# A change to a kernel

A Trainium2 kernel in Tile. Each change is traced through the code before it is run; then its result is given, and at the end why.

## The inputs

From the reference program:

~~~python
D_MODEL = 1024
BATCH = 1
SEQ = 256
DEPTH = 2
N_A_LAYERS = DEPTH // 2
N_B_LAYERS = DEPTH - N_A_LAYERS
CHUNK = 128
A_EXPAND = 2
A_WIDTH = A_EXPAND * D_MODEL
A_GROUPS = 16
A_GROUP_DIM = A_WIDTH // A_GROUPS
HEAD_DIM = 64
N_Q_HEADS = D_MODEL // HEAD_DIM
N_KV_HEADS = max(1, N_Q_HEADS // 8)
Q_PER_KV = N_Q_HEADS // N_KV_HEADS
B_WIDTH = N_Q_HEADS * HEAD_DIM
KV_WIDTH = N_KV_HEADS * HEAD_DIM
WINDOW = 128
ROPE_THETA = 10000.0
EPS = 1e-5
DEPTH_2 = 1
N_HEADS_NA = 8
N_HEADS_DIL = 8
D_NA = N_HEADS_NA * HEAD_DIM
D_DIL = N_HEADS_DIL * HEAD_DIM
D_MIX = D_NA + D_DIL
GRID_W = 64
NA_ROWS_MAX = 8
NA_COLS = 16
DIL_CONFIGS = ((128, 1), (512, 4), (2048, 16))
Q_BLOCK = 128
PEER_HEADS = 8
PEER_NKEYS = 128
PEER_N = PEER_NKEYS * PEER_NKEYS
PEER_DKEY = 256
PEER_TOPK = 16
PEER_TOKEN_BLOCK = 128
EPS_2 = 1e-6
_drawn_inputs = setup_inputs
def setup_inputs(seed=0):
    out = dict(first_inputs(seed))
    for name, value in second_inputs(seed + 1).items():
        if name != "x":
            out[name + "_2"] = value
    return out
def setup_inputs(seed=0):
    import zlib
    import numpy as np
    out = dict(_drawn_inputs(seed))
    spreads = {}
    factors = {'a_norm_g': 2.884,
     'a_ln_g': 7.664,
     'a_ln_b': 7.675,
     'a_bs': 3.901,
     'kv_norm_g': 5.844,
     'b_kv': 2.689,
     'b_norm_g': 5.599,
     'b_bq': 6.683,
     'b_sinks': 2.951,
     'norm1_g_2': 3.843,
     'na_rpb_2': 2.723,
     'out_norm_na_g_2': 60.495,
     'out_norm_dil_g_2': 57.524,
     'final_g_2': 22.632,
     'norm2_g_2': 15.012}
    for name, (base, spread) in spreads.items():
        noise = np.random.default_rng([zlib.crc32(name.encode()), seed]).standard_normal(out[name].shape)
        drawn = base * np.exp(spread * noise) if base else spread * noise
        out[name] = __import__('jax').numpy.asarray(drawn.astype(out[name].dtype))
    for name, factor in factors.items():
        out[name] = (out[name] * factor).astype(out[name].dtype)
    return out
~~~

## The kernel

This version passes the check below. Parts that the changes do not touch are left out, as marked.

~~~python
import math
from contextlib import ExitStack
import numpy as np
import concourse.bass as bass
import concourse.tile as tile
from concourse import mybir
from concourse._compat import with_exitstack
from concourse.masks import make_identity
import concourse._compat as _compat
def _warn_once_fixed(msg, *args, **kwargs):
    pass
_compat.warn_once_per_call_stack = _warn_once_fixed
_compat.log.warn_once_per_call_stack = _warn_once_fixed
try:
    import concourse.bass as _b
    _b.log.warn_once_per_call_stack = _warn_once_fixed
except Exception:
    pass
F32 = mybir.dt.float32
BF16 = mybir.dt.bfloat16
F32R = mybir.dt.float32r
I32 = mybir.dt.int32
U32 = mybir.dt.uint32
AF = mybir.ActivationFunctionType
OP = mybir.AluOpType
AX = mybir.AxisListType
PSUM = bass.MemoryType.PSUM
DRAM = bass.MemoryType.DRAM
P = 128
S = 256
D = 1024
NT = 2
EPS_A = 1e-5
EPS_B = 1e-6
RT_D = 1.0 / 32.0
BIG = 1e30
V_AN, V_KVN, V_BN, V_OG, V_C, V_BS, NV = 0, 8, 16, 24, 32, 40, 56
class Model:
    def __init__(self, ctx, tc, a, out):
        self.ctx, self.tc, self.nc, self.a, self.out = ctx, tc, tc.nc, a, out
        nc = self.nc
        self.C = ctx.enter_context(tc.tile_pool(name="const", bufs=1))
        self.SM = ctx.enter_context(tc.tile_pool(name="small", bufs=2))
        self.ST = ctx.enter_context(tc.tile_pool(name="stream", bufs=1))
        self.HP = ctx.enter_context(tc.tile_pool(name="hT", bufs=1))
        self.PP = ctx.enter_context(tc.tile_pool(name="psum", bufs=4, space=PSUM))
        self.DR = ctx.enter_context(tc.tile_pool(name="dram", bufs=1, space=DRAM))
# ... lines 48 to 58 left out
    POOL_B = 14
# ... lines 60 to 62 left out
    WARM = (11, 8, 4, 4)
    ENG_D = 15
    ENG_BO, ENG_C, ENG_CO = (15, 15), (15, 15, 15, 15, 15, 15), (15, 15)
    WQ_A, WQ_B = 4, 8
    def plan(self, units):
        self.units = units
        self.loaded = 0
        self.split_to = 0
        self.taken = 0
        self.raws, self.pairs = {}, {}
        new = lambda pool, j: tuple(pool.tile([P, 1024], F32R, name=f"{x}{j}") for x in ("hi", "lo"))
        self.free = [(new(self.ST, j), "") for j in range(self.HB)]
        self.free += [(new(self.ST2, j), "deep") for j in range(self.HB, self.HB + self.HB2)]
        self.held = {}
        self.frozen, self.later = False, []
    def more_pairs(self, pool, n):
        for j in range(n):
            pair = tuple(pool.tile([P, 1024], F32R, name=f"{x}x{j}") for x in ("hi", "lo"))
            self.free.append((pair, "once"))
    def load_to(self, n):
        while self.loaded < min(n, len(self.units)):
            src, na = self.units[self.loaded][:2]
            raw = self.ST.tile([P, 1024], F32, name="raw", tag="raw", bufs=self.RB)
            self.nc.sync.dma_start(raw.rearrange("p (a b) -> p a b", a=na), src)
            self.raws[self.loaded] = raw
            self.loaded += 1
    def pair_for(self, i):
        if i == len(self.units) - 1:
            return tuple(self.PV.tile([P, 1024], F32R, name=n, tag=n, bufs=1) for n in ("hi", "lo")), "once"
        for j, (pair, kind) in enumerate(self.free):
            if kind != "deep" or self.units[i][4]:
                return self.free.pop(j)
        return None
    def split_upto(self, n):
        nc = self.nc
        while self.split_to < min(n, len(self.units)) and not self.frozen:
# ... lines 99 to 106 left out
            raw = self.raws.pop(i)
            e = nc.gpsimd if eng == "pool" else nc.vector
            if scale is None:
                nc.scalar.activation(hi, raw, AF.Copy)
# ... lines 111 to 121 left out
    def ahead(self, base):
        for i in sorted(self.held):
            if i < base:
                pair, kind = self.held.pop(i)
                if kind != "once":
                    self.free.append((pair, kind))
        self.split_upto(len(self.units) - (0 if base >= len(self.units) - self.HB - 1 else 1))
    def thaw(self):
        for f in self.later:
            f()
        self.frozen, self.later = False, []
        self.ahead(0)
    def next_unit(self):
        i = self.taken
        self.taken += 1
        self.ahead(i)
        return self.pairs.pop(i)
    def take(self, n):
        i = self.taken
        self.taken += n
        self.ahead(i)
        assert self.split_to >= i + n
        return [self.pairs.pop(i + j) for j in range(n)], lambda j: self.ahead(i + j + 1)
    def defer(self, n, fn):
        self.due.append((self.clock + n, fn))
# ... lines 147 to 165 left out
    def drain_bg(self):
        while self.bg:
            assert self.bg[0]() is not False
            self.bg.pop(0)
    def drain_due(self):
        due, self.due = sorted(self.due, key=lambda q: q[0]), []
        for _, f in due:
            f()
    def warm(self, n):
        ps = self.o_tile()
        for _ in range(n):
            self.nc.tensor.matmul(ps[:, :384], self.spin[:, :P], self.spin, start=True, stop=True)
    def constants(self):
        nc, C, a = self.nc, self.C, self.a
        self.spin = C.tile([P, 384], BF16, name="spin")
        nc.vector.memset(self.spin, 1.0)
        self.warm(self.WARM[0])
        self.vec = C.tile([P, NV], F32, name="vec")
# ... lines 184 to 190 left out
        self.ident = C.tile([P, P], F32, name="ident")
        make_identity(nc, self.ident)
        self.ones = C.tile([P, P], F32R, name="ones")
        nc.vector.memset(self.ones.bitcast(F32), 1.0)
        self.mhalf = C.tile([P, 4], F32, name="mhalf")
        nc.gpsimd.memset(self.mhalf, -0.5)
        self.iota = C.tile([P, P], F32, name="iota")
        nc.gpsimd.iota(self.iota, pattern=[[1, P]], base=0, channel_multiplier=0,
                       allow_small_or_imprecise_dtypes=True)
    def rows(self, pool, name, n, tag=None):
        t = pool.tile([P, n], F32, name=name, tag=tag or name)
        src = self.a[name]
        self.nc.gpsimd.dma_start(t, bass.AP(tensor=src.tensor, offset=src.offset, ap=[[0, P], [1, n]]))
        return t
    def rstd(self, ss, n, eps):
        nc = self.nc
        m = ss.shape[1]
        v = self.SM.tile([P, m], F32, name="rs_v", tag=f"rs_v{m}")
        nc.gpsimd.tensor_scalar(v, ss, 1.0 / n, eps, op0=OP.mult, op1=OP.add)
        r = self.SM.tile([P, m], F32, name="rs_r", tag=f"rs_r{m}", bufs=4)
        nc.gpsimd.tensor_tensor(r, v, self.mhalf[:, :m], op=OP.pow)
        return r
    def rstd_of(self, s0, s1, eps):
        nc = self.nc
        m = s0.shape[1]
        v = self.SM.tile([P, m], F32, name="rs_v", tag=f"rs_v{m}")
        nc.vector.scalar_tensor_tensor(v, s0, eps, s1, op0=OP.add, op1=OP.add)
        r = self.SM.tile([P, m], F32, name="rs_r", tag=f"rs_r{m}", bufs=4)
        nc.gpsimd.tensor_tensor(r, v, self.mhalf[:, :m], op=OP.pow)
        return r
    def rstd2(self, s2, eps1, eps2):
        nc = self.nc
        m = self.SM.tile([P, 2], F32, name="rs_m", tag="rs_m")
        nc.vector.scalar_tensor_tensor(m[:, 0:1], s2[:, 0, 0:1], eps1, s2[:, 1, 0:1], op0=OP.add, op1=OP.add)
        nc.vector.tensor_tensor(m[:, 1:2], s2[:, 0, 1:2], s2[:, 1, 1:2], op=OP.add)
        nc.vector.scalar_tensor_tensor(m[:, 1:2], m[:, 0:1], eps2, m[:, 1:2], op0=OP.mult, op1=OP.add)
        r = self.SM.tile([P, 2], F32, name="rs_r12", tag="rs_r12", bufs=4)
        nc.gpsimd.tensor_tensor(r, m, self.mhalf[:, :2], op=OP.pow)
        return r[:, 0:1], r[:, 1:2]
    def sumsq(self, src, out_col, scale=1.0):
        nc = self.nc
        junk = self.SM.tile([P, src.shape[1]], BF16, name="junk", tag="junk", bufs=1)
        nc.scalar.activation(junk, src, AF.Square, scale=scale, accum_out=out_col)
    def transposes(self, src, kts, dst, scale=None, src_k0=0, bank=None):
        nc = self.nc
        hi, lo = dst
        def turn(k):
            ps = (bank or self.tr_tile)().rearrange("p (a b) -> p a b", a=2)
            for j in range(2):
                for t in range(NT):
                    kk = k + j - src_k0
                    nc.tensor.transpose(ps[:, j, t * P:(t + 1) * P], src[:, t, kk * P:(kk + 1) * P], self.ident)
            return ps
        if scale is None:
            for k in kts[::2]:
                ps = turn(k)
                nc.scalar.activation(hi[:, k:k + 2], ps, AF.Copy)
                nc.vector.tensor_tensor(lo[:, k:k + 2], ps, hi[:, k:k + 2].bitcast(F32), op=OP.subtract)
            return
        for k0 in kts[::4]:
            both = [(k, turn(k)) for k in (k0, k0 + 2)]
            for j in range(2):
                for k, ps in both:
                    sc = scale[:, k + j:k + j + 1]
                    nc.scalar.activation(hi[:, k + j], ps[:, j], AF.Copy, scale=sc)
                    nc.vector.scalar_tensor_tensor(lo[:, k + j], ps[:, j], sc, hi[:, k + j].bitcast(F32),
                                                   op0=OP.mult, op1=OP.subtract)
    def transposes_tok(self, src, t, dst):
        nc = self.nc
        hi, lo = dst
        ts = slice(t * P, (t + 1) * P)
        for g in range(2):
            ps = self.tr_tile()
            for j in range(4):
                k = 4 * g + j
                nc.tensor.transpose(ps[:, j * P:(j + 1) * P], src[:, k * P:(k + 1) * P], self.ident)
            gs, pv = slice(4 * g, 4 * g + 4), ps.rearrange("p (k t) -> p k t", k=4)
            nc.scalar.activation(hi[:, gs, ts], pv, AF.Copy)
            nc.vector.tensor_tensor(lo[:, gs, ts], pv, hi[:, gs, ts].bitcast(F32), op=OP.subtract)
    def modulate(self, dst, r, shift):
        for n in range(2):
            ns = slice(n * 512, (n + 1) * 512)
            self.nc.vector.scalar_tensor_tensor(dst[:, ns], dst[:, ns], r, shift[:, ns], op0=OP.mult, op1=OP.add)
    def mm3(self, out, l, r, start, stop, shared=False):
        nc = self.nc
        nc.tensor.matmul(out, l[0], r[0], start=start, stop=False, skip_group_check=shared)
        nc.tensor.matmul(out, l[0], r[1], start=False, stop=False, skip_group_check=shared)
        nc.tensor.matmul(out, l[1], r[0], start=False, stop=stop, skip_group_check=shared)
    def mm_tile(self):
        return self.PP.tile([P, 512], F32, name="mm", tag="mm")
    def tr_tile(self):
        return self.PP.tile([P, 512], F32, name="tr", tag="tr", bufs=3)
    def o_tile(self):
        return self.PP.tile([P, 512], F32, name="o", tag="o", bufs=1)
    def gemm(self, hT, k0=0, nk=8, width=512, ps=None, first=True, last=True, per=2):
        ps = ps or [self.mm_tile() for _ in range(NT)]
# ... lines 287 to 297 left out
    def gemm_by_tile(self, hT, parts, first, after, hold=False):
# ... lines 299 to 322 left out
    def wunits(self, w, col, k0=0, nk=8, per=2, width=512, scale=None, eng="dve"):
        res = []
        for u in range(nk // per):
            r0 = (k0 + u * per) * P
            res.append((w[r0:r0 + per * P, col:col + width].rearrange("(k p) n -> p k n", p=P), per,
                        None if scale is None else scale + k0 + u * per,
                        eng if isinstance(eng, str) else ("pool", "dve")[eng >> u & 1], True))
        return res
    def u_eng(self, b):
        return "pool" if b < self.POOL_B else "dve"
# ... lines 333 to 365 left out
    def ada_plan(self, silu=True):
        nc = self.nc
        self.silu_c = self.C.tile([P, 8], F32, name="silu_c")
        nc.scalar.activation(self.silu_c, self.vec[:, V_C:V_C + 8], AF.Silu)
        self.mods = {}
    def ada_pieces(self, pieces, tile, gtiles, pair=None):
# ... lines 372 to 374 left out
        def load(pc, k):
            raw[pc, k] = tile("ada", 2)
            nc.gpsimd.dma_start(raw[pc, k], a["ada_w"][k * P:(k + 1) * P, pc * 1024:(pc + 1) * 1024])
        def step(i):
            pc, k = seq[i]
            row = lambda n: bass.AP(tensor=a[n].tensor, offset=a[n].offset + (pc * D if n == "ada_b" else 0),
                                    ap=[[0, P], [1, D]])
            if k == 0:
                load(pc, 0)
                if pc in (1, 4):
                    nc.gpsimd.dma_start(gtiles[pc], row("norm1_g" if pc == 1 else "norm2_g"))
            if k == 5 and pc not in (2, 4):
                bias[pc] = tile("ada_b", 1) if pc == 5 else gtiles[2 if pc < 2 else 4]
                nc.gpsimd.dma_start(bias[pc], row("ada_b"))
            if k < 7:
                load(pc, k + 1)
# ... lines 391 to 399 left out
        def finish(pc):
            hi = lo = None
            if pair:
                hi, lo = pair()
                nc.scalar.activation(hi, acc[pc], AF.Copy)
                nc.gpsimd.tensor_tensor(lo, acc[pc], hi.bitcast(F32), op=OP.subtract)
            if pc not in bias:
                bias[pc] = tile("ada_acc", 1) if pair else tile("ada", 2)
                src = a["ada_b"]
                nc.gpsimd.dma_start(bias[pc], bass.AP(tensor=src.tensor, offset=src.offset + pc * D, ap=[[0, P], [1, D]]))
            self.defer(self.ADA_L if pair or pc == 4 else 0, lambda: product(pc, hi, lo, bias.pop(pc)))
        def product(pc, hi, lo, bias):
# ... lines 412 to 428 left out
    def block_a(self):
        nc, a = self.nc, self.a
        ctx = ExitStack()
        PA = ctx.enter_context(self.tc.tile_pool(name="pa", bufs=1))
        h, hT = self.h, self.hT
        self.load_to(self.RB)
        wsT = PA.tile([P, 16, P], F32, name="wsT")
        ln_g = PA.tile([P, 2048], F32, name="a_ln_g")
        ln_b = PA.tile([P, 2048], F32, name="a_ln_b")
        def late_loads():
            for t, n in ((ln_g, "a_ln_g"), (ln_b, "a_ln_b")):
                nc.gpsimd.dma_start(t, bass.AP(tensor=a[n].tensor, offset=a[n].offset, ap=[[0, P], [1, 2048]]))
            nc.gpsimd.dma_start(wsT, a["wsT"])
            nc.gpsimd.affine_select(wsT, wsT, pattern=[[0, 16], [1, P]], compare_op=OP.is_ge, fill=0.0,
                                    base=0, channel_multiplier=-1)
        self.defer(4, late_loads)
        self.ada_plan()
        tile = lambda n, b, t=F32: PA.tile([P, 1024], t, name=n, tag=n, bufs=b)
        pair = lambda: (tile("ada", 2, F32R), tile("ada", 2, F32R))
        self.gt = [self.G12.tile([P, D], F32, name=f"mod{i}") for i in range(3)]
        self.ada_units = self.ada_pieces((0, 1, 2), tile, dict(enumerate(self.gt)), pair)
        self.defer(8, lambda: setattr(self, "ada_rate", 0.5))
        self.transposes(h, list(range(self.T0)), hT, scale=self.vec[:, V_AN:V_AN + 8])
        self.warm(self.WARM[1])
        self.split_upto(1)
        self.transposes(h, list(range(self.T0, 8)), hT, scale=self.vec[:, V_AN:V_AN + 8])
        ss = self.SM.tile([P, NT], F32, name="ss", tag="ss")
        rsd = {}
        def stats_x():
            for t in range(NT):
                self.sumsq(h[:, t], ss[:, t:t + 1])
            rsd[0] = self.rstd(ss, D, EPS_A)
        self.defer(2, stats_x)
        v = PA.tile([P, NT, 2048], F32, name="v")
        stats = PA.tile([P, NT, 4, 6], F32, name="stats")
# ... lines 464 to 470 left out
        mv = PA.tile([P, NT, 2], F32, name="mv")
# ... lines 472 to 474 left out
        nmr = PA.tile([P, NT], F32, name="nmr")
        nc.vector.scalar_tensor_tensor(nmr, mv[:, :, 0], -1.0, lr, op0=OP.mult, op1=OP.mult)
        def ln_apply(c):
            cs = slice(c * 512, (c + 1) * 512)
            for t in range(NT):
                nc.scalar.activation(v[:, t, cs], v[:, t, cs], AF.Identity, scale=lr[:, t:t + 1], bias=nmr[:, t:t + 1])
            nc.vector.tensor_tensor(v[:, :, cs], v[:, :, cs], ln_g[:, None, cs].to_broadcast([P, NT, 512]), op=OP.mult)
            nc.vector.tensor_tensor(v[:, :, cs], v[:, :, cs], ln_b[:, None, cs].to_broadcast([P, NT, 512]), op=OP.add)
        ug = PA.tile([P, NT, 2048], F32, name="ug")
        yT = (PA.tile([P, 16, S], F32R, name="yThi"), PA.tile([P, 16, S], F32R, name="yTlo"))
# ... lines 485 to 487 left out
                g0 = c * 4 + g2 * 2
                ps = self.tr_tile()
                for j in range(2):
                    g = g0 + j
                    nc.tensor.matmul(ps[:, j * S:(j + 1) * S].rearrange("p (t d) -> p t d", t=NT), wsT[:, g, :],
                                     v[:, :, g * P:(g + 1) * P], start=True, stop=True)
                for j in range(2):
                    g = g0 + j
                    gs = slice(g * P, (g + 1) * P)
                    nc.vector.scalar_tensor_tensor(
                        ug[:, :, gs], ps[:, j * S:(j + 1) * S].rearrange("p (t d) -> p t d", t=NT), bs[:, g:g + 1],
                        ug[:, :, gs], op0=OP.add, op1=OP.mult)
        for c in range(4):
            self.defer(2, lambda c=c: ln_apply(c))
            ps = self.gemm(hT)
            sg = PA.tile([P, NT, 512], F32, name="sg", tag="sg", bufs=2)
            for t in range(NT):
                nc.scalar.activation(sg[:, t], ps[t], AF.Silu, scale=rs[:, t:t + 1])
            ps = self.gemm(hT)
            for t in range(NT):
                nc.vector.scalar_tensor_tensor(ug[:, t, c * 512:(c + 1) * 512], ps[t], rs[:, t:t + 1], sg[:, t],
                                               op0=OP.mult, op1=OP.mult)
            self.defer(1, lambda c=c: spatial(c))
            self.defer(3, lambda c=c: self.transposes(ug, list(range(4 * c, 4 * c + 4)), yT))
        self.ssb = self.SM.tile([P, 2, NT], F32, name="ssb", tag="ssb", bufs=1)
        for n in range(2):
            ps = self.gemm(yT, nk=16)
            for t in range(NT):
                ns = slice(n * 512, (n + 1) * 512)
                nc.vector.tensor_tensor(h[:, t, ns], h[:, t, ns], ps[t], op=OP.add)
                self.sumsq(h[:, t, ns], self.ssb[:, n, t:t + 1], RT_D)
            self.defer(1 + n, lambda n=n: self.transposes(h, list(range(4 * n, 4 * n + 4)), hT))
        assert not self.ada_units
        ctx.close()
    def attn(self, pool, items, qT, kT, v, bias, sink, osink, ready=lambda: True):
        nc = self.nc
        st = {}
        def score(i):
            tt, heads, kt = items[i]
            nk = len(kt) * P
            ps = self.tr_tile()
            pe = pool.tile([P, 512], F32, name="pe", tag="pe", bufs=3)
            key = "sum", tt, heads[0] // 8
            if key not in st:
                st[key] = pool.tile([P, 2, 8], F32, name="den", tag="den", bufs=3)
                st["min", key] = self.SM.tile([P, 8], F32, name="nm", tag="nm", bufs=3), []
            sm, (nm, seen) = st[key], st["min", key]
            for j, hd in enumerate(heads):
                js = slice(j * nk, (j + 1) * nk)
                nc.tensor.matmul(ps[:, js], qT(hd)[:, tt * P:(tt + 1) * P], kT(hd)[:, kt[0] * P:kt[0] * P + nk],
                                 start=True, stop=True)
            for j, hd in enumerate(heads):
                js = slice(j * nk, (j + 1) * nk)
                s = pool.tile([P, nk], F32, name="sc", tag="sc", bufs=4)
                nc.vector.tensor_tensor_reduce(s, ps[:, js], bias(hd, tt), scale=1.0,
                                               scalar=sink[:, hd:hd + 1] if sink is not None else BIG,
                                               op0=OP.add, op1=OP.min, accum_out=nm[:, hd % 8:hd % 8 + 1])
                nc.scalar.activation(pe[:, js], s, AF.Exp, scale=-1.0, bias=nm[:, hd % 8:hd % 8 + 1],
                                     accum_out=sm[:, 0, hd % 8:hd % 8 + 1])
                seen.append(hd)
            if sink is not None and len(seen) == 8:
                g0 = heads[0] // 8 * 8
                nc.vector.tensor_tensor(sm[:, 1], nm, sink[:, g0:g0 + 8], op=OP.subtract)
                nc.scalar.activation(sm[:, 1], sm[:, 1], AF.Exp)
            st[i] = pe
        def tr(i):
            tt, heads, kt = items[i]
            n = len(kt)
            ps = self.tr_tile()
            pe = st.pop(i)
            m = len(heads) * n
            for q in range(m):
                nc.tensor.transpose(ps[:, q * P:(q + 1) * P], pe[:, q * P:(q + 1) * P], self.ident)
            pT = pool.tile([P, 512], F32, name="pT", tag="pT", bufs=2)
            if i % 2:
                nc.vector.tensor_copy(pT[:, :m * P], ps[:, :m * P])
            else:
                nc.scalar.activation(pT[:, :m * P], ps[:, :m * P], AF.Copy)
            st[i] = pT
        def ov(i):
            tt, heads, kt = items[i]
            pT = st.pop(i)
            grp = heads[0] // 8
            if ("o", tt, grp) not in st:
                st["o", tt, grp] = self.o_tile()
            o = st["o", tt, grp]
            for j, hd in enumerate(heads):
                for q, kk in enumerate(kt):
                    c = j * len(kt) + q
                    nc.tensor.matmul(o[:, (hd % 8) * 64:(hd % 8 + 1) * 64], pT[:, c * P:(c + 1) * P], v(hd, kk),
                                     start=q == 0, stop=q == len(kt) - 1)
            if heads[-1] % 8 == 7:
                osink(tt, grp, st.pop(("o", tt, grp)), st.pop(("sum", tt, grp)))
        n = len(items)
        for i in range(n + 3):
            if i < n:
                self.bg.append(lambda i=i: score(i))
            if 0 <= i - 2 < n:
                self.bg.append(lambda i=i: tr(i - 2))
            if 0 <= i - 3 < n:
                self.bg.append(lambda i=i: ov(i - 3) if ready() else False)
    def block_b(self):
        nc, a = self.nc, self.a
        ctx = ExitStack()
        PB = ctx.enter_context(self.tc.tile_pool(name="pb", bufs=1))
        h, hT = self.h, self.hT
        rs = self.rstd_of(self.ssb[:, 0], self.ssb[:, 1], EPS_A)
        sub = ExitStack()
        AT = sub.enter_context(self.tc.tile_pool(name="ab", bufs=1))
        r1 = AT.tile([P, 512], F32, name="r1")
        r2 = AT.tile([P, 512], F32, name="r2")
        b_bq = self.rows(PB, "b_bq", 1024)
        b_kv = self.rows(PB, "b_kv", 256)
        rope = PB.tile([P, NT, 128], F32, name="rope")
        nc.gpsimd.dma_start(rope, a["rope"].rearrange("(t p) d -> p t d", p=P))
        nsink = self.rows(PB, "b_sinks", 16)
        mask = PB.tile([P, S], F32, name="mask")
        nc.gpsimd.memset(mask, 0.0)
        nc.gpsimd.affine_select(mask[:, :P], mask[:, :P], pattern=[[1, P]], compare_op=OP.is_gt, fill=BIG,
                                base=0, channel_multiplier=-1)
        nc.gpsimd.affine_select(mask[:, P:], mask[:, P:], pattern=[[-1, P]], compare_op=OP.is_ge, fill=BIG,
                                base=0, channel_multiplier=1)
        self.bias_tables(AT)
        fng = self.rows(PB, "final_norm_g", 1024)
        self.defer(5, lambda: nc.vector.tensor_scalar(nsink, nsink, -1.0, None, op0=OP.mult))
        q = PB.tile([P, NT, 1024], F32, name="q")
        qT = PB.tile([P, 8, S], F32, name="qT")
        kv = PB.tile([P, NT, 256], F32, name="kv")
        kd = PB.tile([P, NT, 2, 2, 64], F32, name="kd")
        kT = PB.tile([P, 2, S], F32, name="kT")
        def rotate(src, t, nh, dsts):
            w = nh * 64
            x = src.rearrange("p (h d) -> p h d", d=64)
            u1, u2 = r1[:, :w].rearrange("p (h d) -> p h d", d=64), r2[:, :w].rearrange("p (h d) -> p h d", d=64)
            cos, sin = rope[:, t, :64], rope[:, t, 64:]
            nc.vector.tensor_tensor(u1, x, cos[:, None, :].to_broadcast([P, nh, 64]), op=OP.mult)
            nc.vector.tensor_tensor(u2[:, :, :32], x[:, :, 32:], sin[:, None, :32].to_broadcast([P, nh, 32]), op=OP.mult)
            nc.vector.tensor_tensor(u2[:, :, 32:], x[:, :, :32], sin[:, None, 32:].to_broadcast([P, nh, 32]), op=OP.mult)
            for d in dsts:
                nc.vector.tensor_tensor(d, u1, u2, op=OP.add)
        def q_evac(c, ps):
            cs = slice(c * 512, (c + 1) * 512)
            for t in range(NT):
                nc.vector.scalar_tensor_tensor(q[:, t, cs], ps[t], rs[:, t:t + 1], b_bq[:, cs], op0=OP.mult, op1=OP.add)
        def q_rot(c):
            cs = slice(c * 512, (c + 1) * 512)
            for t in range(NT):
                rotate(q[:, t, cs], t, 8, [q[:, t, cs].rearrange("p (h d) -> p h d", d=64)])
        def q_tr(c):
            for k in range(4 * c, 4 * c + 4, 2):
                ps = self.tr_tile().rearrange("p (a b) -> p a b", a=2)
                for j in range(2):
                    for t in range(NT):
                        nc.tensor.transpose(ps[:, j, t * P:(t + 1) * P], q[:, t, (k + j) * P:(k + j + 1) * P], self.ident)
                nc.scalar.activation(qT[:, k:k + 2], ps, AF.Copy, scale=-0.125)
        q_evac(0, self.gemm(hT))
        ps = self.gemm(hT, per=4, width=256)
        for t in range(NT):
            nc.vector.scalar_tensor_tensor(kv[:, t], ps[t][:, :256], rs[:, t:t + 1], b_kv, op0=OP.mult, op1=OP.add)
            rotate(kv[:, t, :128], t, 2, [kd[:, t, :, 0], kd[:, t, :, 1]])
        def k_tr():
            ps = self.tr_tile().rearrange("p (a b) -> p a b", a=2)
            for n in range(2):
                for t in range(NT):
                    nc.tensor.transpose(ps[:, n, t * P:(t + 1) * P], kd[:, t, n].rearrange("p a d -> p (a d)"), self.ident)
            nc.vector.tensor_copy(kT, ps)
        y = q
        yT = (PB.tile([P, 8, S], F32R, name="yThi"), PB.tile([P, 8, S], F32R, name="yTlo"))
        sg = PB.tile([P, NT, 1024], F32, name="sgb")
        done, gated = set(), set()
        def o_evac(tt, grp, o, den):
            nc.vector.tensor_tensor(den[:, 0], den[:, 0], den[:, 1], op=OP.add)
            nc.vector.reciprocal(den[:, 0], den[:, 0])
            gs = slice(grp * 512, (grp + 1) * 512)
            yo = y[:, tt, gs]
            nc.vector.tensor_tensor(yo.rearrange("p (h d) -> p h d", d=64), o.rearrange("p (h d) -> p h d", d=64),
                                    den[:, 0][:, :, None].to_broadcast([P, 8, 64]), op=OP.mult)
            done.add((tt, grp))
            gate(grp)
        def gate(grp):
            if not {(0, grp), (1, grp), ("g", grp)} <= done or grp in gated:
                return
            gated.add(grp)
            gs = slice(grp * 512, (grp + 1) * 512)
            nc.vector.tensor_tensor(y[:, :, gs], y[:, :, gs], sg[:, :, gs], op=OP.mult)
            self.defer(1, lambda: self.transposes(y, list(range(4 * grp, 4 * grp + 4)), yT))
        items = []
        for grp in range(2):
            items += [(0, list(range(8 * grp + i, 8 * grp + 8, 2)), [0]) for i in range(2)]
            items += [(1, [8 * grp + i, 8 * grp + i + 2], [0, 1]) for i in (0, 1, 4, 5)]
        kTv = lambda hd: kT[64 * (hd % 2):64 * (hd % 2) + 64, hd // 8]
        qTv = lambda hd: qT[64 * (hd % 2):64 * (hd % 2) + 64, hd // 2]
        vv = lambda hd, kk: kv[:, kk, 128 + 64 * (hd // 8):128 + 64 * (hd // 8) + 64]
        bb = lambda hd, tt: mask if tt else mask[:, P:]
        def start():
            self.attn(AT, items, qTv, kTv, vv, bb, nsink, o_evac)
            self.rate = self.RATE_B
        q_rot(0)
        self.defer(1, k_tr)
        self.defer(2, lambda: q_tr(0))
        self.defer(3, start)
        q_evac(1, self.gemm(hT))
        q_rot(1)
        self.defer(2, lambda: q_tr(1))
        for c in range(2):
            ps = self.gemm(hT)
            for t in range(NT):
                nc.scalar.activation(sg[:, t, c * 512:(c + 1) * 512], ps[t], AF.Silu, scale=rs[:, t:t + 1])
            done.add(("g", c))
            gate(c)
        ps = [self.gemm(yT, nk=4, last=False) for n in range(2)]
        self.drain_bg()
        self.drain_due()
        sub.close()
        self.more_pairs(ctx.enter_context(self.tc.tile_pool(name="xb", bufs=1)), 3)
        hf = qT.rearrange("p k t -> p (k t)").rearrange("p (t d) -> p t d", t=NT)
        s2 = [self.SM.tile([P, 2, 2], F32, name="s2", tag="s2") for _ in range(NT)]
        self.xn = xn = sg
        half = lambda n: slice(n * 512, (n + 1) * 512)
        rr = {}
        def add(t, n):
            nc.vector.tensor_tensor(h[:, t, half(n)], h[:, t, half(n)], ps[n][t], op=OP.add)
            self.sumsq(h[:, t, half(n)], s2[t][:, n, 0:1], RT_D)
        def weigh(t, n):
            nc.vector.tensor_tensor(hf[:, t, half(n)], h[:, t, half(n)], fng[:, half(n)], op=OP.mult)
        def pre(t, n):
            self.sumsq(hf[:, t, half(n)], s2[t][:, n, 1:2], RT_D)
            nc.vector.tensor_tensor(xn[:, t, half(n)], hf[:, t, half(n)], self.gt[1][:, half(n)], op=OP.mult)
            if n:
                rr[t] = self.rstd2(s2[t], EPS_A, EPS_B)
                self.later.append(lambda: nc.scalar.activation(h[:, t], hf[:, t], AF.Copy, scale=rr[t][0]))
        def after(t, n):
            if (t, n) == (1, 1):
                self.warm(self.WARM[2])
                self.transposes_tok(xn[:, 0], 0, hT)
                pre(1, 0)
            add(t, n)
            if (t, n) == (1, 0):
                self.modulate(xn[:, 0], rr[0][1], self.gt[0])
            weigh(t, n)
            if (t, n) != (1, 0):
                pre(t, n)
            if (t, n) == (1, 1):
                self.modulate(xn[:, 1], rr[1][1], self.gt[0])
        self.gemm_by_tile(yT, [(ps[n], 4, 2) for n in range(2)], False, after, True)
        self.PBctx = ctx
    def bias_tables(self, pool):
        nc, a = self.nc, self.a
        nam = pool.tile([P, 64], F32, name="nam")
        nc.gpsimd.dma_start(nam, a["na_mask"])
        flip = pool.tile([P, P], F32, name="flip")
        nc.gpsimd.memset(flip, 0.0)
        for base in (-63, -191):
            nc.gpsimd.affine_select(flip, flip, pattern=[[1, P]], compare_op=OP.not_equal, fill=1.0,
                                    base=base, channel_multiplier=1)
        rpb = a["rpb"]
        rev = {}
        def load(t):
            rev[t] = pool.tile([P, 4, 8, 64], F32, name="rev", tag="rev", bufs=1)
            for r in range(2):
                nc.gpsimd.dma_start(
                    rev[t][r * 64:(r + 1) * 64].rearrange("p j h c -> p (j h) c"),
                    bass.AP(tensor=rpb.tensor, offset=rpb.offset + (7 - 2 * t - r) * 8 * 127,
                            ap=[[1, 64], [127, 32], [1, 64]]))
        def put(t, g):
            ps = self.tr_tile()
            nc.tensor.matmul(ps.rearrange("p (h j c) -> p h j c", h=2, j=4), flip,
                             rev[t][:, :, 2 * g:2 * g + 2, :].rearrange("p j h c -> p h j c"), start=True, stop=True)
            nc.vector.tensor_tensor(self.nab[:, t, 2 * g:2 * g + 2].rearrange("p h (j c) -> p (h j) c", j=4),
                                    nam[:, None, :].to_broadcast([P, 8, 64]),
                                    ps.rearrange("p (a c) -> p a c", c=64), op=OP.subtract)
            if g == 3 and t == 0:
                load(1)
        load(0)
        for t in range(NT):
            for g in range(4):
                self.defer(self.FLIP + 6 * t + g, lambda t=t, g=g: put(t, g))
    def block_c(self):
        nc, a = self.nc, self.a
        x1, hT, xn = self.h, self.hT, self.xn
        psv = [self.mm_tile() for _ in range(NT)]
        def after_v(t, i):
            if t == 0:
                self.transposes_tok(xn[:, 1], 1, hT)
                self.thaw()
        self.gemm_by_tile(hT, [(psv, 0, 4)], True, after_v)
        self.PBctx.close()
        ctx = ExitStack()
        PC = ctx.enter_context(self.tc.tile_pool(name="pc", bufs=1))
        tile_ = lambda n, b: PC.tile([P, 1024], F32, name=n, tag=n, bufs=b)
        self.ada_units = self.ada_pieces((3, 4), tile_, {3: self.gt[0], 4: self.gt[1]})
        self.defer(self.ADA_0, lambda: setattr(self, "ada_rate", self.ADA_C))
        sub = ExitStack()
        AT = sub.enter_context(self.tc.tile_pool(name="ac", bufs=1))
        dib = AT.tile([P, NT, 8, S], F32, name="dib")
        self.defer(self.DIB, lambda: nc.gpsimd.dma_start(dib, a["dil"].rearrange("(t p) h k -> p t h k", p=P)))
        qkT = PC.tile([P, 4, 4, S], F32, name="qkT")
        vs = PC.tile([P, 2, NT, 512], F32, name="vs")
        for t in range(NT):
            nc.vector.tensor_copy(vs[:, 0, t], psv[t])
        def proj_T(slot, scale):
            ps = [self.mm_tile() for _ in range(2)]
            for u in range(4):
                hi, lo = self.next_unit()
                for j in range(2):
                    k = 2 * u + j
                    for c in range(4):
                        cs = slice(j * 512 + c * P, j * 512 + (c + 1) * P)
                        o = ps[c // 2][:, (c % 2) * S:(c % 2 + 1) * S]
                        self.mm3(o, (hi[:, cs], lo[:, cs]), (hT[0][:, k], hT[1][:, k]), k == 0 and c % 2 == 0,
                                 k == 7 and c % 2 == 1, shared=True)
                self.tick()
            for i in range(2):
                dst = qkT[:, slot, 2 * i:2 * i + 2]
                nc.scalar.activation(dst, ps[i].rearrange("p (a b) -> p a b", a=2), AF.Copy, scale=scale)
        yo = PC.tile([P, NT, 1024], F32, name="yo")
        yT = (PC.tile([P, 8, S], F32R, name="yThi"), PC.tile([P, 8, S], F32R, name="yTlo"))
        og = self.vec[:, V_OG:V_OG + 8]
        def o_evac(slot):
            def f(tt, grp, o, den):
                nc.vector.reciprocal(den[:, 0], den[:, 0])
                dst = yo[:, tt, slot * 512:(slot + 1) * 512]
                nc.vector.tensor_tensor(dst.rearrange("p (h d) -> p h d", d=64), o.rearrange("p (h d) -> p h d", d=64),
                                        den[:, 0][:, :, None].to_broadcast([P, 8, 64]), op=OP.mult)
                ss = self.SM.tile([P, 1], F32, name="ss1", tag="ss1", bufs=4)
                self.sumsq(dst, ss)
                rs = self.rstd(ss, 512, EPS_B)
                nc.vector.tensor_scalar(dst, dst, rs, None, op0=OP.mult)
                if tt == 1:
                    self.defer(self.O_LAG, lambda: turn(slot))
            return f
        vs_ready = []
        turned = []
        def turn(slot):
            self.transposes(yo, list(range(4 * slot, 4 * slot + 4)), yT, scale=og,
                            bank=None if slot else self.mm_tile)
            turned.append(slot)
        def run_attn(slot, bias, rate):
            items = [(t, [i, i + 2], [0, 1]) for t in range(NT) for i in (0, 1, 4, 5)]
            half = lambda hd: slice(64 * (hd % 2), 64 * (hd % 2) + 64)
            self.attn(AT, items, lambda hd: qkT[half(hd), 2 * slot, hd // 2], lambda hd: qkT[half(hd), 2 * slot + 1, hd // 2],
                      lambda hd, kk: vs[:, slot, kk, hd * 64:(hd + 1) * 64], lambda hd, tt: bias[:, tt, hd], None,
                      o_evac(slot), lambda: slot == 0 or vs_ready)
            self.rate = rate
        proj_T(0, -0.125)
        proj_T(1, 1.0)
        run_attn(0, self.nab, self.RATE_C1)
        proj_T(2, -0.125)
        proj_T(3, 1.0)
        run_attn(1, dib, self.RATE_C1)
        ps = self.gemm(hT)
        for t in range(NT):
            nc.vector.tensor_copy(vs[:, 1, t], ps[t])
        vs_ready.append(1)
        self.rate = self.RATE_C2
        while not turned:
            self.tick()
        ps = [self.gemm(yT, nk=4, last=False) for n in range(2)]
        self.drain_bg()
        self.drain_due()
        assert not self.ada_units
        sub.close()
        self.more_pairs(ctx.enter_context(self.tc.tile_pool(name="xc", bufs=1)), 3)
        s1 = [self.SM.tile([P, 2], F32, name="s1", tag="s1") for _ in range(NT)]
        self.x2d = self.DR.tile([S, D], F32, name="x2d")
        tmp, rr = {}, {}
        xm = qkT.rearrange("p s k t -> p (s k t)")[:, :2 * D].rearrange("p (t d) -> p t d", t=NT)
        half = lambda n: slice(n * 512, (n + 1) * 512)
        def gate(t, n):
            tmp[t, n] = PC.tile([P, 512], F32, name="x2t", tag="x2t", bufs=2)
            nc.vector.tensor_tensor(tmp[t, n], ps[n][t], self.gt[2][:, half(n)], op=OP.mult)
        def add(t, n):
            nc.vector.tensor_tensor(x1[:, t, half(n)], x1[:, t, half(n)], tmp[t, n], op=OP.add)
        def pre(t, n):
            self.sumsq(x1[:, t, half(n)], s1[t][:, n:n + 1], RT_D)
            nc.vector.tensor_tensor(xm[:, t, half(n)], x1[:, t, half(n)], self.gt[1][:, half(n)], op=OP.mult)
            if n:
                rr[t] = self.rstd_of(s1[t][:, 0:1], s1[t][:, 1:2], EPS_B)
        def after(t, n):
            if (t, n) == (1, 1):
                self.warm(self.WARM[3])
                self.transposes_tok(xm[:, 0], 0, hT)
                pre(1, 0)
            gate(t, n)
            if (t, n) == (1, 0):
                self.modulate(xm[:, 0], rr[0], self.gt[0])
            add(t, n)
            if (t, n) != (1, 0):
                pre(t, n)
            if n:
                nc.scalar.dma_start(self.x2d[t * P:(t + 1) * P, :], x1[:, t])
            if (t, n) == (1, 1):
                self.modulate(xm[:, 1], rr[1], self.gt[0])
        self.gemm_by_tile(yT, [(ps[n], 4, 2) for n in range(2)], False, after, True)
        self.wq_first = [self.mm_tile() for _ in range(NT)]
        def after_q(t, i):
            if t == 0:
                self.transposes_tok(xm[:, 1], 1, hT)
                self.thaw()
        self.gemm_by_tile(hT, [(self.wq_first, 0, 4)], True, after_q)
        ctx.close()
    def wq_mm(self, o, u, c):
        for k in range(8):
            ks = slice(k * P, (k + 1) * P)
            self.mm3(o[:, c], (u[0][:, ks], u[1][:, ks]), (self.hT[0][:, k, c], self.hT[1][:, k, c]), k == 0, k == 7)
    def peer(self):
        nc, a, hT = self.nc, self.a, self.hT
        ctx = ExitStack()
        PE_ = ctx.enter_context(self.tc.tile_pool(name="pg", bufs=1))
        G = PE_.tile([P, P, S], F32, name="G")
        ctx2 = ExitStack()
        PR = ctx2.enter_context(self.tc.tile_pool(name="pr", bufs=1))
        i50 = self.iota[:, :50]
        scb = G[:, 112:128, :].rearrange("p b t -> p (b t)").rearrange("p (h t q n) -> p h t q n", h=8, t=NT, q=2)
        scratch = G[:, 88:112, :].rearrange("p b t -> p (b t)")
        used = [0]
        def carve(*shape):
            n = int(np.prod(shape))
            r = scratch[:, used[0]:used[0] + n]
            used[0] += n
            assert used[0] <= 24 * S
            if len(shape) == 1:
                return r
            names = "abcd"[:len(shape)]
            return r.rearrange(f"p ({' '.join(names)}) -> p {' '.join(names)}", **dict(zip(names, shape)))
        tv = carve(NT, 8, 2, 16)
        ti = carve(NT, 8, 2, 16).bitcast(U32)
        skT = carve(2, P)
        nc.scalar.dma_start(skT, a["skT"])
        qts = [carve(2, S) for _ in range(3)]
        qn = G[:, 84:88, :].rearrange("p b t -> p (b t)").rearrange("p (t n) -> p t n", t=NT)
        slotT = PR.tile([P, 3, S], F32, name="slotT")
        wks = [carve(P), carve(P)]
        tif, cv, ci, eq = carve(8, 2, 16), carve(8, 50), carve(8, 50), carve(16, 50)
        bv, bjf, ids, g_ = carve(8, 16), carve(8, 16), carve(8, 16), carve(8, 16)
        idf, idi = carve(2, P), carve(2, P).bitcast(I32)
        def scores(hd, qs):
            ps = self.tr_tile()
            for t in range(NT):
                for p_ in range(2):
                    c = (t * 2 + p_) * P
                    nc.tensor.matmul(ps[:, c:c + P], qs[:, p_, t * P:(t + 1) * P], skT[:, p_], start=True, stop=True)
            nc.scalar.activation(scb[:, hd], ps.rearrange("p (t q n) -> p t q n", t=NT, q=2), AF.Copy)
        def top16(vals, tvo, tio, n):
            wks.append(wks.pop(0))
            wk = wks[0][:, :n]
            nc.vector.max(tvo[:, 0:8], vals)
            nc.vector.max_index(tio[:, 0:8], tvo[:, 0:8], vals)
            nc.vector.match_replace(wk, tvo[:, 0:8], vals, -3e38)
            nc.vector.max(tvo[:, 8:16], wk)
            nc.vector.max_index(tio[:, 8:16], tvo[:, 8:16], wk)
        def route_part(hd, t, p_):
            top16(scb[:, hd, t, p_], tv[:, t, hd, p_], ti[:, t, hd, p_], P)
        RT = {}
        def cands(t):
            nc.vector.tensor_copy(tif, ti[:, t])
            nc.vector.tensor_scalar(tif[:, :, 0], tif[:, :, 0], 128.0, None, op0=OP.mult)
            for dst, s0, s1 in ((cv, tv[:, t, :, 0], tv[:, t, :, 1]), (ci, tif[:, :, 0], tif[:, :, 1])):
                off = 0
                for i in range(8):
                    n = 16 // (i + 1)
                    nc.vector.tensor_tensor(dst[:, :, off:off + n], s0[:, :, i:i + 1].to_broadcast([P, 8, n]),
                                            s1[:, :, :n], op=OP.add)
                    off += n
                nc.vector.tensor_tensor(dst[:, :, 42:50], s0[:, :, 8:16], s1[:, :, 0:1].to_broadcast([P, 8, 8]), op=OP.add)
            RT[t] = PR.tile([P, 8, 16], U32, name="bj", tag="bj")
        def best(t, hd):
            top16(cv[:, hd], bv[:, hd], RT[t][:, hd], 50)
        def best_ids(t, hd):
            nc.vector.tensor_copy(bjf[:, hd], RT[t][:, hd])
            nc.vector.tensor_tensor(eq, i50[:, None, :].to_broadcast([P, 16, 50]),
                                    bjf[:, hd][:, :, None].to_broadcast([P, 16, 50]), op=OP.is_equal)
            nc.vector.tensor_tensor(eq, eq, ci[:, hd][:, None, :].to_broadcast([P, 16, 50]), op=OP.mult)
            nc.vector.tensor_reduce(ids[:, hd], eq, axis=AX.X, op=OP.add)
        def gates(t):
# ... lines 963 to 965 left out
            sm = PR.tile([P, 8], F32, name="gs", tag="gs")
# ... lines 967 to 974 left out
        def gates_T(t):
            ps = self.tr_tile()
            ts = slice(t * P, (t + 1) * P)
            for j, src in enumerate((idf[:, 0], idf[:, 1], g_.rearrange("p h k -> p (h k)"))):
                nc.tensor.transpose(ps[:, j * P:(j + 1) * P], src, self.ident)
            nc.vector.tensor_copy(slotT[:, :, ts], ps[:, :3 * P].rearrange("p (j n) -> p j n", j=3))
        state = {"tok": 0, "blk": 0, "step": 0, "credit": 0.0}
        groups = list(range(0, S, 4))
        ohs, gps = {}, {}
        def g_onehots(t0):
            o = PR.tile([P, 4, P], F32, name="oh", tag="oh", bufs=2)
            og = PR.tile([P, 4, P], F32, name="ohg", tag="ohg", bufs=2)
            for j in range(4):
                t = t0 + j
                nc.vector.tensor_scalar(o[:, j], self.iota, slotT[:, 1, t:t + 1], None, op0=OP.is_equal)
                nc.vector.tensor_scalar(og[:, j], self.iota, slotT[:, 0, t:t + 1], slotT[:, 2, t:t + 1],
                                        op0=OP.is_equal, op1=OP.mult)
            ohs[t0] = (o, og)
        def g_product(t0):
            gps[t0] = ps = self.tr_tile()
            o, og = ohs.pop(t0)
            for j in range(4):
                nc.tensor.matmul(ps[:, j * P:(j + 1) * P], o[:, j], og[:, j], start=True, stop=True)
        def g_store(t0):
            src = gps.pop(t0).rearrange("p (t b) -> p b t", t=4)
            nb = state["blk"]
            if nb:
                nc.vector.tensor_tensor(G[:, :nb, t0:t0 + 4], G[:, :nb, t0:t0 + 4], src[:, :nb], op=OP.mult)
            if nb < P:
                nc.scalar.activation(G[:, nb:, t0:t0 + 4], src[:, nb:], AF.Copy)
            state["tok"] = t0 + 4
        ups = {}
        def u_store(b):
            o = ups.pop(b)
            nt = state["tok"]
            if nt:
                ge = PR.tile([P, S], F32, name="ge", tag="ge", bufs=2)
                nc.scalar.activation(ge[:, :nt], o[:, :nt], AF.Gelu)
                nc.vector.tensor_tensor(G[:, b, :nt], ge[:, :nt], G[:, b, :nt], op=OP.mult)
            if nt < S:
                nc.scalar.activation(G[:, b, nt:], o[:, nt:], AF.Gelu)
            state["blk"] = b + 1
# ... lines 1017 to 1043 left out
        W = {}
        def wsplit(b):
            if b >= P:
                return
            pool, bufs = (PV, 3) if b else (PE_, 1)
            hi = pool.tile([P, S], F32R, name="whi", tag="whi", bufs=bufs)
            lo = pool.tile([P, S], F32R, name="wlo", tag="wlo", bufs=bufs)
            nc.scalar.activation(hi, G[:, b], AF.Copy)
            nc.vector.tensor_tensor(lo, G[:, b], hi.bitcast(F32), op=OP.subtract)
            W[b] = (hi, lo)
# ... lines 1054 to 1056 left out
        def q_turn(hd):
            ps = self.tr_tile().rearrange("p (a b) -> p a b", a=2)
            for j in range(2):
                for t in range(NT):
                    cs = slice((2 * hd + j) * P, (2 * hd + j + 1) * P)
                    nc.tensor.transpose(ps[:, j, t * P:(t + 1) * P], qn[:, t, cs], self.ident)
            nc.scalar.activation(qts[hd % 3], ps, AF.Copy)
        def q_done(hd, n):
            self.defer(n, lambda: scores(hd, qts[hd % 3]))
            for t in range(NT):
                for p_ in range(2):
                    self.bg.append(lambda t=t, p_=p_: route_part(hd, t, p_))
# ... lines 1069 to 1101 left out
        PV = self.PV = ctx.enter_context(self.tc.tile_pool(name="pv", bufs=1))
        ys = [[self.mm_tile() for _ in range(2)] for _ in range(NT)]
        def v_mm(t, n, w, v, b):
            ts, ns = slice(t * P, (t + 1) * P), slice(n * 512, (n + 1) * 512)
            self.mm3(ys[t][n], (w[0][:, ts], w[1][:, ts]), (v[0][:, ns], v[1][:, ns]), b == 0, b == P - 1)
# ... lines 1107 to 1111 left out
        def tile_(n, bufs):
            spare[n].append(spare[n].pop(0))
            return spare[n][0]
        last = 3
        wsplit(1)
        for b in range(P - last):
# ... lines 1118 to 1123 left out
            if b == 40:
                src = a["final_g"]
                nc.gpsimd.dma_start(fg, bass.AP(tensor=src.tensor, offset=src.offset, ap=[[0, P], [1, D]]))
                nc.gpsimd.dma_start(x2, self.x2d.rearrange("(t p) d -> p t d", p=P))
                self.ada_units = self.ada_pieces([5], tile_, {5: g2}, lambda: [
                    PV.tile([P, 1024], F32R, name=n, tag=n, bufs=1) for n in ("hi", "lo")])
# ... lines 1130 to 1135 left out
        for t in range(NT):
            s3 = self.SM.tile([P, 2], F32, name="s1", tag="s1")
            for n in range(2):
# ... lines 1139 to 1143 left out
                self.sumsq(x2[:, t, c], s3[:, n:n + 1], RT_D)
                eng = nc.vector if t and n else nc.gpsimd
                eng.tensor_tensor(xf[:, t, c], x2[:, t, c], fg[:, c], op=OP.mult)
            rs = self.rstd_of(s3[:, 0:1], s3[:, 1:2], EPS_B)
# ... lines 1148 to 1155 left out
    def run(self):
        tc = self.tc
        with tc.tile_pool(name="resid", bufs=1) as self.R, tc.tile_pool(name="g12", bufs=1) as self.G12, \
                tc.tile_pool(name="stream2", bufs=1) as self.ST2:
            self.plan(self.all_units())
            self.h = self.R.tile([P, NT, D], F32, name="h")
            self.constants()
            self.hT = (self.HP.tile([P, 8, S], F32R, name="hThi"), self.HP.tile([P, 8, S], F32R, name="hTlo"))
            self.block_a()
            with tc.tile_pool(name="tables", bufs=1) as T:
                self.nab = T.tile([P, NT, 8, S], F32, name="nab")
# ... lines 1167 to 1170 left out
def model_kernel(ctx, tc, args, out):
    Model(ctx, tc, args, out).run()
# ... lines 1173 to 1188 left out
def _layout(inp):
    f = {k: np.ascontiguousarray(np.asarray(v)) for k, v in inp.items()}
    col = lambda v: v.reshape(-1, P).T
    ada_b = f["ada_b_2"][0].reshape(6, 1024)
# ... lines 1193 to 1208 left out
    r.update(_tables())
    return {k: np.ascontiguousarray(v) for k, v in r.items()}
def kernel(**inputs):
    import concourse.bacc as _bacc
    from concourse.bass_utils import run_bass_kernel_spmd as _run
    arrays = _layout(inputs)
    nc = _bacc.Bacc("TRN2", target_bir_lowering=False, num_devices=1)
    args = {k: nc.dram_tensor(f"in_{k}", v.shape, mybir.dt.from_np(v.dtype), kind="ExternalInput").ap()
            for k, v in arrays.items()}
    out = nc.dram_tensor("out_0", (1, S, D), F32, kind="ExternalOutput").ap()
    with tile.TileContext(nc) as tc:
        model_kernel(tc, args, out.rearrange("b s d -> (b s) d"))
    r = _run(nc, [{f"in_{k}": v for k, v in arrays.items()}], core_ids=[0])
    return r.results[0]["out_0"]
~~~

## The check

Each version is built for the chip and then run in the instruction-level simulator with its race detector on. The run must end, and the outputs must be finite and agree with the reference within bounds. A version can fail by a data race, a semaphore race, a deadlock, NaN or inf, wrong values, a read of memory that it has not written, or a refusal by the build. The simulator fills memory that was never written with NaN and refuses most reads of bytes that still belong to an earlier tile. Tile gives a tile its slot at its first write; tiles of one tag take their slots in the order in which the code first writes them, while other ready work may be reordered; a deadlock over slots is found when the kernel is built.

## Change 1, to the kernel above

~~~diff
--- before.py
+++ after.py
@@ -614,7 +614,8 @@
         qT = PB.tile([P, 8, S], F32, name="qT")
         kv = PB.tile([P, NT, 256], F32, name="kv")
         kd = PB.tile([P, NT, 2, 2, 64], F32, name="kd")
-        kT = PB.tile([P, 2, S], F32, name="kT")
+        kT = PB.tile([P, 2, 2, S], F32, name="kT")
+        nc.gpsimd.memset(kT, 0.0)
         def rotate(src, t, nh, dsts):
             w = nh * 64
             x = src.rearrange("p (h d) -> p h d", d=64)
@@ -650,7 +651,9 @@
             for n in range(2):
                 for t in range(NT):
                     nc.tensor.transpose(ps[:, n, t * P:(t + 1) * P], kd[:, t, n].rearrange("p a d -> p (a d)"), self.ident)
-            nc.vector.tensor_copy(kT, ps)
+            for half in range(2):
+                hs = slice(64 * half, 64 * half + 64)
+                nc.vector.tensor_copy(kT[hs, :, half], ps[hs])
         y = q
         yT = (PB.tile([P, 8, S], F32R, name="yThi"), PB.tile([P, 8, S], F32R, name="yTlo"))
         sg = PB.tile([P, NT, 1024], F32, name="sgb")
@@ -675,8 +678,8 @@
         for grp in range(2):
             items += [(0, list(range(8 * grp + i, 8 * grp + 8, 2)), [0]) for i in range(2)]
             items += [(1, [8 * grp + i, 8 * grp + i + 2], [0, 1]) for i in (0, 1, 4, 5)]
-        kTv = lambda hd: kT[64 * (hd % 2):64 * (hd % 2) + 64, hd // 8]
-        qTv = lambda hd: qT[64 * (hd % 2):64 * (hd % 2) + 64, hd // 2]
+        kTv = lambda hd: kT[:, hd // 8, hd % 2]
+        qTv = lambda hd: qT[:, hd // 2]
         vv = lambda hd, kk: kv[:, kk, 128 + 64 * (hd // 8):128 + 64 * (hd // 8) + 64]
         bb = lambda hd, tt: mask if tt else mask[:, P:]
         def start():
~~~

### Trace

1. The hunks, in order.
- Hunk 1: `kT` in pool `pb` grows from `[P, 2, S]` to `[P, 2, 2, S]` fp32, and a GpSimd `memset(kT, 0.0)` is added.
- Hunk 2: in `k_tr`, one PSUM-to-SBUF copy becomes two 64-partition copies, `kT[hs, :, half]` from `ps[hs]` (tag `tr`).
- Hunk 3: `kTv` and `qTv` now span all 128 partitions, so the score matmuls of block B contract over K=128 instead of 64.

2. Space. `kT` goes from 2·256·4 = 2048 to 4096 bytes per partition, 2048 more. Pools `pb` and `ab` are open together, and later `pb` and `xb` (3 pairs, 24576 bytes). Printed `pb` tiles: b_bq 4096, b_kv 1024, rope 1024, nsink 64, mask 1024, fng 4096, q 8192, qT 8192, kv 2048, kd 2048, kT 4096, yT 16384, sgb 8192, which is 60480 bytes. For comparison, `pa` holds wsT 8192, ln_g and ln_b 16384, v 16384, ug 16384, yT 32768, sg 8192 and ada tags of at least 16384, over 114000 bytes. Block B adds `nab` (16384) and `xb`, giving 60480 + 16384 + 24576 = 101440, below that. With `ab` in place of `xb`: r1 and r2 4096, nam 256, flip 512, rev 8192, pe 6144, sc 4096, pT 4096, den about 200, so about 27600, for a total near 104500, also below block A. `HB`, `HB2` and `RB` are left out, so the absolute total cannot be formed. The stream pools are opened in `__init__` and `run`, outside both blocks.

3. Memset. The destination is SBUF, which GpSimd can write. It is the first write of `kT` and covers all 4096 bytes. Its GpSimd neighbours are the `fng` DMA before it and later deferred DMAs, none touching `kT`. It is traced before `k_tr` (`self.defer(1, k_tr)`), so the copies are write-after-write on the same tile and Tile draws that dependency. The slot waits only for `pa` bytes to be released, and no `pa` reader depends on `kT`, so no cycle forms.

4. Copies. `ps` is `[P, 2, 256]`. `kd[:, t, n]` holds the rotated key of kv head n twice (`[kd[:, t, :, 0], kd[:, t, :, 1]]`), so partitions 0–63 and 64–127 of `ps[:, n]` both hold Kᵀ of head n.
- half 0: `kT[0:64, :, 0]`, shape `[64, 2, 256]`, from `ps[0:64]`, shape `[64, 2, 256]`.
- half 1: `kT[64:128, :, 1]` from `ps[64:128]`.
Shapes match and input and output start on the same partition. There is one PSUM input and no pair of SBUF inputs. All four transposes fill the bank before it is read. Afterwards `kT[:, n, 0]` is K over zeros and `kT[:, n, 1]` is zeros over K.

5. Values. `qT[:, k]` holds the transposed q columns k·128 to (k+1)·128: head 2k on partitions 0–63, head 2k+1 on 64–127.
- hd 0: `qT[:, 0]` against `kT[:, 0, 0]` gives q0·K0 + q1·0.
- hd 5: `qT[:, 2]` against `kT[:, 0, 1]` gives q4·0 + q5·K0.
- hd 15: `qT[:, 7]` against `kT[:, 1, 1]` gives q15·K1.
Each equals the former product. Could 0 times NaN appear? `nc.scalar.activation(qT[:, k:k + 2], ps, ...)` writes all 128 partitions in one instruction from finite q, so the extra half is written whenever the wanted half is.

6. Matmul operands. `lhsT` is `[128, 128]`, `rhs` is `kT(hd)[:, kt[0]*P : kt[0]*P+nk]`, `[128, 128]` for tt 0 and `[128, 256]` for tt 1, within S = 256. Both are fp32 and start at partition 0. Output slices are 4·128 or 2·256 = 512 columns, one bank, each with `start=True, stop=True`. The Trainium skill, "PSUM — Partial Sum Buffer", states that such a start clears bits and leaves data, so neighbouring slices survive. It also warns against different row tiles writing one bank; every score matmul now uses the full array, which removes that case.

7. Order of reads. Does the wider read reach a not-yet-written part of `qT`? Each head reads the same k slice as before, so it needs the same `q_tr(0)` or `q_tr(1)`. `tick` is left out, but the diff adds no `defer` or tick, so trace order is unchanged. The later alias `hf` of `qT` is written after `drain_bg`, and Tile orders it after these reads. Block C passes its own lambdas over `qkT` and never names `kT`.

8. Weighing. No fault was found. The riskiest new access is the score matmul reading the 64 partitions of `kT` that no copy writes; `nc.gpsimd.memset(kT, 0.0)` closes it. The remaining doubt is the 2048 extra bytes against a total that cannot be summed, though block A's printed tiles outweigh block B's. The version is expected to pass.

Verdict before the run: it passes the check (chance of passing: 88 in 100).

### Result

The version passed the check. It also gave the right result on a Trainium2 chip.

## Why change 1 passed

A near version failed with a data race:

~~~text
PsumBankConflict: PSUM bank conflict (core 0): PE WRITE(tr_1904) and the earlier PE WRITE(tr_1904) both use PSUM bank 2, partitions 0-31, and nothing orders them: the earlier instruction is PE instruction #1045 and engine PE is only synchronized with PE instructions through #1031. PSUM collision: two Tensor Engine matmuls from different row tiles (stationary operands at SBUF partitions 0 and 64, tiling mode 64x128) write the same PSUM bank quadrant (partitions 0-127 and 0-127) without ordering. The PE array runs different row tiles of one tiling mode concurrently; on trn2 this is NRT error 1004 (PSUM_COLLISION) at 4 or more fp32 columns per matmul and silently wrong sums at 1-2 columns.
[cut]
~~~

From that version to this one:

~~~diff
--- before.py
+++ after.py
@@ -615,5 +615,6 @@
         kv = PB.tile([P, NT, 256], F32, name="kv")
         kd = PB.tile([P, NT, 2, 2, 64], F32, name="kd")
-        kT = PB.tile([P, 2, S], F32, name="kT")
+        kT = PB.tile([P, 2, 2, S], F32, name="kT")
+        nc.gpsimd.memset(kT, 0.0)
         def rotate(src, t, nh, dsts):
             w = nh * 64
@@ -651,5 +652,7 @@
                 for t in range(NT):
                     nc.tensor.transpose(ps[:, n, t * P:(t + 1) * P], kd[:, t, n].rearrange("p a d -> p (a d)"), self.ident)
-            nc.vector.tensor_copy(kT, ps)
+            for half in range(2):
+                hs = slice(64 * half, 64 * half + 64)
+                nc.vector.tensor_copy(kT[hs, :, half], ps[hs])
         y = q
         yT = (PB.tile([P, 8, S], F32R, name="yThi"), PB.tile([P, 8, S], F32R, name="yTlo"))
@@ -674,8 +677,8 @@
         items = []
         for grp in range(2):
-            items += [(0, list(range(8 * grp + 4 * i, 8 * grp + 4 * i + 4)), [0]) for i in range(2)]
-            items += [(1, [8 * grp + i, 8 * grp + i + 1], [0, 1]) for i in (0, 2, 4, 6)]
-        kTv = lambda hd: kT[64 * (hd % 2):64 * (hd % 2) + 64, hd // 8]
-        qTv = lambda hd: qT[64 * (hd % 2):64 * (hd % 2) + 64, hd // 2]
+            items += [(0, list(range(8 * grp + i, 8 * grp + 8, 2)), [0]) for i in range(2)]
+            items += [(1, [8 * grp + i, 8 * grp + i + 2], [0, 1]) for i in (0, 1, 4, 5)]
+        kTv = lambda hd: kT[:, hd // 8, hd % 2]
+        qTv = lambda hd: qT[:, hd // 2]
         vv = lambda hd, kk: kv[:, kk, 128 + 64 * (hd // 8):128 + 64 * (hd // 8) + 64]
         bb = lambda hd, tt: mask if tt else mask[:, P:]
@@ -824,5 +827,5 @@
             turned.append(slot)
         def run_attn(slot, bias, rate):
-            items = [(t, [i, i + 1], [0, 1]) for t in range(NT) for i in (0, 2, 4, 6)]
+            items = [(t, [i, i + 2], [0, 1]) for t in range(NT) for i in (0, 1, 4, 5)]
             half = lambda hd: slice(64 * (hd % 2), 64 * (hd % 2) + 64)
             self.attn(AT, items, lambda hd: qkT[half(hd), 2 * slot, hd // 2], lambda hd: qkT[half(hd), 2 * slot + 1, hd // 2],
~~~

The rule comes from the message and agrees with the Trainium skill, "PSUM — Partial Sum Buffer": matmuls from different row tiles of one tiling mode may not write the same PSUM bank quadrant without ordering. `score` puts all heads of an item into one `self.tr_tile()`.

In the near version `[8 * grp + i, 8 * grp + i + 1]` paired an even and an odd head, and `qT[64 * (hd % 2):64 * (hd % 2) + 64, hd // 2]` started their stationary operands at partitions 0 and 64, as the message reports for `tr_1904`. The pair is likely block B's score matmuls; the message names no source line, and block C had the same pairing.

Here `qT[:, hd // 2]` and `kT[:, hd // 8, hd % 2]` span 128 partitions, so block B has one row tile. The kernel before change 1 had the 64-row slices and was protected by same-parity items such as `i + 2`. Block C keeps its `half(hd)` slices and relies on `[i, i + 2]` alone. Full-height operands with mixed-parity items: not run.

The new risk is the 64 partitions of each `kT[:, n, half]` that no copy writes. `nc.gpsimd.memset(kT, 0.0)` zeroes them, cancelling the other head's finite q. Removing it: not run.

The trace in hindsight. Steps 3 and 5 decided it: the memset covers the uncopied halves.

Step 6, "every score matmul now uses the full array", is false for block C, whose `qkT[half(hd), ...]` operands still span 64 partitions. There `[i, i + 2]` prevents the bank conflict, and the trace never named that pairing. Its "which removes that case" is also wrong for block B, where same-parity items already kept each tile to one row tile before the change.

Step 2, "ada tags of at least 16384, over 114000 bytes", was a guess at left-out lines of `ada_pieces`. The printed tags `ada` (8192) and `ada_acc` (4096) give 12288, so 110592 for the `pa` tiles that step 2 lists, still above block B's 104448.

Step 7 rested on the unchanged `defer` calls, with `tick` left out. The pass settles the doubt over the 2048 extra bytes.

To carry over. When several matmuls of one tiling mode write the same PSUM bank quadrant and nothing orders them, list the start partition of each stationary operand and check that all use the same row tile. When a 64-row contraction is widened to 128 by padding, find the line that zeroes the padding and confirm that the other operand's extra rows are written and finite.
